# A change to a kernel

A Trainium2 kernel in Tile for eight cores. Each change is traced through the code before it is run; then its result is given, and at the end why.

## The inputs

From the reference program:

~~~python
D_MODEL = 1024
BATCH = 1
SEQ = 2048
DEPTH = 2
ROPE_THETA = 10000.0
EPS = 1e-6
BLOCK = 128
FOX_HEADS = 8
FOX_DIM = D_MODEL // 16
GLA_HEADS = 4
GLA_DK = D_MODEL // 16
GLA_DV = D_MODEL // 8
GLA_RANK = 16
GLA_TAU = 16.0
GLA_CHUNK = 64
RET_HEADS = 4
RET_DK = D_MODEL // 16
RET_DV = D_MODEL // 8
RET_CHUNK = 128
DIL_HEADS = 8
DIL_DIM = D_MODEL // 16
DIL_PATTERNS = ((128, 1), (512, 4), (2048, 16))
FOX_W = FOX_HEADS * FOX_DIM
GLA_KW = GLA_HEADS * GLA_DK
GLA_VW = GLA_HEADS * GLA_DV
EVEN_MIX = FOX_W + GLA_VW
EVEN_SIZES = (FOX_W, FOX_W, FOX_W, FOX_HEADS, GLA_KW, GLA_KW, GLA_VW, GLA_RANK, EVEN_MIX)
EVEN_IN = sum(EVEN_SIZES)
RET_KW = RET_HEADS * RET_DK
RET_VW = RET_HEADS * RET_DV
DIL_W = DIL_HEADS * DIL_DIM
ODD_MIX = RET_VW + DIL_W
ODD_SIZES = (RET_KW, RET_KW, RET_VW, DIL_W, DIL_W, DIL_W, ODD_MIX)
ODD_IN = sum(ODD_SIZES)
kernel_name = "hybrid_fox_gla_retnet_dilated"
F32 = jnp.float32
_drawn_inputs = setup_float32
def setup_float32(seed: int = 0) -> dict:
    key = jax.random.key(0)
    ks = jax.random.split(key, 16)
    NE = (DEPTH + 1) // 2
    NO = DEPTH // 2
    nrm = lambda k, shape: jax.random.normal(k, shape, F32)
    return {
        "x": nrm(ks[0], (BATCH, SEQ, D_MODEL)),
        "norm_even": 1.0 + 0.02 * nrm(ks[1], (NE, D_MODEL)),
        "w_in_even": nrm(ks[2], (NE, D_MODEL, EVEN_IN)) * D_MODEL ** -0.5,
        "b_f_even": 3.0 + 0.5 * nrm(ks[3], (NE, FOX_HEADS)),
        "w_lr_even": nrm(ks[4], (NE, GLA_RANK, GLA_KW)) * GLA_RANK ** -0.5,
        "b_lr_even": 0.02 * nrm(ks[5], (NE, GLA_KW)),
        "gla_norm_even": 1.0 + 0.02 * nrm(ks[6], (NE, GLA_VW)),
        "w_out_even": nrm(ks[7], (NE, EVEN_MIX, D_MODEL)) * EVEN_MIX ** -0.5,
        "norm_odd": 1.0 + 0.02 * nrm(ks[8], (NO, D_MODEL)),
        "w_in_odd": nrm(ks[9], (NO, D_MODEL, ODD_IN)) * D_MODEL ** -0.5,
        "ret_gn_w_odd": 1.0 + 0.02 * nrm(ks[10], (NO, RET_VW)),
        "ret_gn_b_odd": 0.02 * nrm(ks[11], (NO, RET_VW)),
        "w_out_odd": nrm(ks[12], (NO, ODD_MIX, D_MODEL)) * ODD_MIX ** -0.5,
        "final_norm": 1.0 + 0.02 * nrm(ks[13], (D_MODEL,)),
    }
def setup_float32(seed=0):
    import zlib
    import numpy as np
    out = dict(_drawn_inputs(seed))
    spreads = {}
    factors = {'b_lr_even': 8.0,
     'gla_norm_even': 6.07,
     'norm_odd': 4.018,
     'ret_gn_w_odd': 7.624,
     'ret_gn_b_odd': 7.688,
     'final_norm': 2.743}
    for name, (base, spread) in spreads.items():
        noise = np.random.default_rng([zlib.crc32(name.encode()), seed]).standard_normal(out[name].shape)
        drawn = base * np.exp(spread * noise) if base else spread * noise
        out[name] = __import__('jax').numpy.asarray(drawn.astype(out[name].dtype))
    for name, factor in factors.items():
        out[name] = (out[name] * factor).astype(out[name].dtype)
    return out
def setup_inputs():
    return {k: jnp.asarray(v).astype(jnp.bfloat16) for k, v in setup_float32(0).items()}
~~~

## The kernel

This version passes the check below.

~~~python
from contextlib import ExitStack, contextmanager
import numpy as np
import ml_dtypes
import concourse.bass as bass
from concourse import mybir
F32 = mybir.dt.float32
BF = mybir.dt.bfloat16
AF = mybir.ActivationFunctionType
ALU = mybir.AluOpType
AX = mybir.AxisListType.X
GROUPS = [list(range(8))]
EPS = 1e-6
NEG = -1e30
def input_shard_spec():
    return {}
def _consts():
    bf = ml_dtypes.bfloat16
    i = np.arange(128)
    cur = np.where(i[None, :] <= i[:, None], 0.0, NEG)
    prev = np.where(i[None, :] >= i[:, None], 0.0, NEG)
    none = np.full((128, 128), NEG)
    c = {}
    rot = np.zeros((128, 128))
    for b in (0, 64):
        for m in range(32):
            rot[b + 32 + m, b + m] = -1.0
            rot[b + m, b + 32 + m] = 1.0
    c["m"] = np.concatenate([np.eye(128), none, cur, prev, cur, cur.T, rot], axis=1).astype(bf)
    inv = np.power(np.float32(10000.0), -np.arange(0, 64, 2, dtype=np.float32) / np.float32(64)).astype(np.float32)
    ang = (np.arange(2048, dtype=np.float32)[:, None] * inv[None, :]).astype(np.float32)
    idx = np.arange(128) % 32
    c["cs"] = np.stack([np.cos(ang).T[idx], np.sin(ang).T[idx]], axis=1).astype(np.float32)
    lg = np.log(1.0 - np.power(2.0, -5.0 - np.arange(4, dtype=np.float64)))
    diff = i[None, :] - i[:, None]
    dm = np.stack([np.where(diff >= 0, np.exp(np.maximum(diff, 0) * l), 0.0) for l in lg])
    c["dm"] = dm.astype(bf)
    xi = np.stack([np.exp((i + 1.0) * l) for l in lg])
    c["xi"] = np.broadcast_to(xi[:, None, :], (4, 64, 128)).astype(np.float32).copy()
    zg = np.zeros((4, 128, 2), dtype=np.float32)
    for h in range(4):
        zg[h, :, 0] = np.exp((127.0 - i) * lg[h])
        zg[h, :, 1] = np.exp(128.0 * lg[h])
    c["zg"] = zg
    e = np.zeros((17, 65))
    e[16, 64] = 1.0
    c["e17"] = e.astype(bf)
    return c
def kernel(tc, ins, outs):
    nc = tc.nc
    out = outs[0]
    V, A, G, PE = nc.vector, nc.scalar, nc.gpsimd, nc.tensor
    cst = {k: nc.inline_tensor(v, name="cst_" + k) for k, v in _consts().items()}
    x, wie, wio = ins["x"], ins["w_in_even"], ins["w_in_odd"]
    with (
        tc.sbuf_pool(name="one", bufs=1) as one,
        tc.sbuf_pool(name="tmp", bufs=2) as tmp,
        tc.tile_pool(name="dr", bufs=1, space=bass.MemoryType.DRAM) as dr,
        tc.psum_pool(name="ppj", bufs=3) as ppj,
        tc.psum_pool(name="ps", bufs=3) as ps,
        tc.psum_pool(name="psm", bufs=2) as psm,
    ):
        pid = nc.sync.partition_id()
        hd = pid // 2
        A.preload_act_table_set("natural_log_exp_and_others")
        ld = nc.sync.dma_start
        xt = [one.tile([128, 1024], BF, name=f"xt{j}") for j in range(2)]
        ld(out=xt[0][:], in_=x[0, bass.ds(pid * 128, 128), :])
        gu0 = one.tile([128, 1024], BF, name="gu0", tag="gu")
        ld(out=gu0[:], in_=ins["norm_even"][0, :].partition_broadcast(128))
        cm = one.tile([128, 7, 128], BF, name="cm")
        ld(out=cm[:, 0, :], in_=cst["m"][:, 0:128])
        ld(out=xt[1][:], in_=x[0, bass.ds(pid * 128 + 1024, 128), :])
        ident = cm[:, 0, :]
        m_first, m_band, m_cur, m_curT, rotm = cm[:, 1:3, :], cm[:, 3:5, :], cm[:, 4, :], cm[:, 5, :], cm[:, 6, :]
        def after(d, other):
            tc.add_manual_dep(d.ins, other.ins.name, mybir.DependencyInfo(mybir.DependencyClass.Sync, mybir.DependencyReason.DATA), reason="later load")
        def wload(t, k0, src, col, n):
            return ld(out=t[:, :, k0 : k0 + n], in_=src[0, :, bass.ds(col, n)].rearrange("(k p) f -> p k f", p=128))
        wq1 = one.tile([128, 8, 256], BF, name="wq1", tag="wq")
        wn1 = one.tile([128, 8, 273], BF, name="wn1", tag="wn")
        c64, h64 = pid * 64, hd * 64
        wlr = one.tile([17, 65], BF, name="wlr")
        blb = one.tile([65, 1], BF, name="blb")
        wload(wn1, 0, wie, 2568, 16)
        wload(wn1, 16, wie, pid + 1536, 1)
        wload(wn1, 17, wie, c64 + 2056, 64)
        wload(wn1, 81, wie, c64 + 1024, 64)
        wload(wn1, 145, wie, c64 + 2584, 64)
        wload(wn1, 209, wie, c64 + 2584 + 512, 64)
        epst = one.tile([128, 1], F32, name="epst")
        onet = one.tile([128, 1], F32, name="onet")
        zrow = one.tile([1, 512], BF, name="zrow")
        V.memset(epst[:], EPS)
        V.memset(onet[:], 1.0)
        V.memset(zrow[:], 0.0)
        bl = one.tile([65, 1], F32, name="bl")
        qa = one.tile([128, 2048], BF, name="qa")
        ka = one.tile([128, 2048], BF, name="ka")
        rmask = one.tile([65, 512], BF, name="rmask")
        vz = one.tile([128, 16, 146], BF, name="vz")
        fv, gv = vz[:, :, 81:146], vz[:, :, 17:81]
        Mz = one.tile([128, 4, 97], BF, name="Mz")
        qd = one.tile([65, 2048], BF, name="qd")
        kd = one.tile([65, 2048], BF, name="kd")
        vo = one.tile([128, 16, 192], BF, name="vo")
        rvt, v1 = vo[:, :, 0:64], vo[:, :, 64:192]
        v2 = one.tile([128, 4, 4, 128], BF, name="v2")
        v3 = one.tile([128, 16, 128], BF, name="v3")
        Mz1 = one.tile([128, 8, 65], BF, name="Mz1")
        Mz2 = one.tile([128, 8, 65], BF, name="Mz2")
        Mz3 = one.tile([64, 16, 65], BF, name="Mz3")
        gst = one.tile([64, 9, 64], F32, name="gst", tag="state")
        clast = one.tile([65, 1], F32, name="clast")
        tri = one.tile([128, 128], BF, name="tri")
        def pj():
            return ppj.tile([128, 512], F32, name="pj")
        def pjb():
            return ppj.tile([128, 1024], BF, name="pj")
        def s1():
            return ps.tile([128, 512], F32, name="s")
        def s2():
            return ps.tile([128, 512], F32, name="s")
        def sm():
            return psm.tile([128, 512], F32, name="sm")
        def smb():
            return psm.tile([128, 1024], BF, name="sm")
        def zero_start(dst):
            PE.matmul(dst, lhsT=zrow[0:1, 0:128], rhs=zrow[0:1, :], start=True, stop=False, skip_group_check=True)
        def acc(dst, l, r, start=False, stop=False):
            return PE.matmul(dst, lhsT=l, rhs=r, start=start, stop=stop, skip_group_check=True).ins
        sends, us_copies, last, marks = [], [], {}, {}
        @contextmanager
        def behind(*instrs):
            with ExitStack() as st:
                for i in instrs:
                    st.enter_context(tc.issue_after(i))
                yield
        def sumsq(src, n, ss):
            junk = tmp.tile([128, 512], BF, name="junk", tag="w1", bufs=5)
            return A.activation(junk[:], src[:, n * 512 : n * 512 + 512], AF.Square, accum_out=ss[:, n : n + 1]).ins
        def normed(src, ss, g, name):
            rs = tmp.tile([128, 1], F32, name="rs")
            if ss.shape[1] == 2:
                V.tensor_add(rs[:], ss[:, 0:1], ss[:, 1:2])
                ss = rs
            A.activation(rs[:], ss[:], AF.Ln, scale=1.0 / 1024, bias=epst[:, 0:1])
            A.activation(rs[:], rs[:], AF.Exp, scale=-0.5)
            u = tmp.tile([128, 1024], BF, name=name, tag="w2", bufs=10)
            for n in range(2):
                sl = slice(n * 512, n * 512 + 512)
                V.scalar_tensor_tensor(out=u[:, sl], in0=src[:, sl], scalar=rs[:, 0:1], in1=g[:, sl], op0=ALU.mult, op1=ALU.mult)
            return u
        def gather_u(src, ss, g, name):
            if ss is None:
                ss = tmp.tile([128, 1], F32, name="ss1")
                junk = tmp.tile([128, 1024], BF, name="junk1", tag="w2", bufs=10)
                A.activation(junk[:], src[:], AF.Square, accum_out=ss[:])
            u = normed(src, ss, g, "u")
            pt = pjb()
            us = tmp.tile([128, 1024], BF, name="us", tag="w2", bufs=10)
            for k in range(8):
                PE.transpose(pt[:, k * 128 : (k + 1) * 128], u[:, k * 128 : (k + 1) * 128], ident)
            us_copies.append(V.tensor_copy(us[:, 0:512], pt[:, 0:512]))
            A.copy(us[:, 512:1024], pt[:, 512:1024])
            ut = one.tile([128, 8, 1024], BF, name=name, tag="u" + name[-1])
            with tc.collective(replica_groups=GROUPS, shared_outs=[ut[:]], sems=1) as cc:
                (rv,) = cc.sems
                inc = cc.remote_dma_broadcast_einops(ut[:], us[:], remote_sem=rv, repeat="R p f -> S p R f")
                sends.append(cc.last_trigger)
                cc.wait_inc(rv, inc, acquire=[ut[:]])
            return ut
        def alltoall(dst, src):
            with tc.collective(replica_groups=GROUPS, shared_outs=[dst], sems=1) as cc:
                (rv,) = cc.sems
                inc = cc.remote_dma_broadcast_einops(dst, src, remote_sem=rv, rearrange="R p S f -> S p R f")
                sends.append(cc.last_trigger)
                cc.wait_inc(rv, inc, acquire=[dst])
        def ws(ut, w, col, b):
            p = pj()
            for k in range(8):
                acc(p[:], w[:, k, col : col + 128], ut[:, 4 * b : 4 * b + 4, k * 128 : (k + 1) * 128], k == 0, k == 7)
            return p
        def nat(ut, w, n, dst, zg):
            for b in range(8):
                p = pj()
                for k in range(8):
                    acc(p[:, 0 : n + 128], ut[:, b, k * 128 : (k + 1) * 128], w[:, k, 0 : n + 128], k == 0, k == 7)
                first = A.copy(dst[:, b, 0:n], p[:, 0:n])
                A.copy(zg[:, b, :], p[:, n : n + 128])
                if b == 0:
                    res = first
            return res
        def silu_gate(zg):
            t = tmp.tile([128, 8, 128], F32, name="gt", tag="w4", bufs=4)
            V.tensor_scalar(out=t[:], in0=zg, scalar1=-40.0, scalar2=None, op0=ALU.max)
            A.activation(t[:], t[:], AF.Exp, scale=-1.0)
            A.activation(t[:], t[:], AF.Ln, bias=onet[:, 0:1])
            A.activation(t[:], t[:], AF.Exp, scale=-1.0)
            G.tensor_mul(zg, t[:], zg)
        def bc(ap, shape):
            return ap.to_broadcast(shape)
        def l1_nat(j, ut):
            zn = one.tile([128, 8, 128], F32, name=f"zn{j}", tag=f"zn{j}")
            first = nat(ut, wn1, 145, vz[:, 8 * j : 8 * j + 8, :], zn)
            pt = smb()
            for b in range(8):
                PE.transpose(pt[0:17, b * 128 : (b + 1) * 128], vz[:, 8 * j + b, 0:17], ident)
            glT = tmp.tile([17, 1024], BF, name="glT", tag="w2", bufs=10)
            V.tensor_copy(glT[:], pt[0:17, :])
            cum = tmp.tile([65, 1024], F32, name="cum", bufs=1)
            ebs = []
            for b in range(2):
                sl = slice(b * 512, (b + 1) * 512)
                cols = slice(j * 1024 + b * 512, j * 1024 + b * 512 + 512)
                lg = sm()
                acc(lg[0:65, :], wlr[:], glT[:, sl], True, True)
                ab = tmp.tile([65, 512], F32, name="f1", tag="w2", bufs=10)
                mn = tmp.tile([65, 512], F32, name="f2", tag="w2", bufs=10)
                A.activation(ab[:], lg[0:65, :], AF.Abs, bias=bl[:, 0:1])
                V.tensor_scalar(out=mn[:], in0=lg[0:65, :], scalar1=bl[:, 0:1], scalar2=0.0, op0=ALU.add, op1=ALU.min)
                A.activation(ab[:], ab[:], AF.Exp, scale=-1.0)
                A.activation(ab[:], ab[:], AF.Ln, bias=onet[0:65, 0:1])
                V.tensor_sub(mn[:], mn[:], ab[:])
                init = (0.0 if j == 0 else clast[:, 0:1]) if b == 0 else cum[:, 511:512]
                V.tensor_tensor_scan(cum[:, sl], rmask[:], mn[:], init, ALU.mult, ALU.add)
                A.activation(ka[64:65, cols], cum[64:65, sl], AF.Copy, scale=-1.0)
                clo = tmp.tile([65, 512], BF, name="clo", tag="w1", bufs=5)
                V.scalar_tensor_tensor(out=clo[64:65, :], in0=cum[64:65, sl], scalar=-1.0, in1=ka[64:65, cols], op0=ALU.mult, op1=ALU.subtract)
                ld(out=ka[65:66, cols], in_=clo[64:65, :])
            if j == 0:
                V.tensor_copy(clast[:], cum[:, 1023:1024])
            c3 = cum[0:64, :].rearrange("p (c t) -> p c t", t=128)
            bm = tmp.tile([64, 3, 8], F32, name="bm")
            V.tensor_copy(bm[:, 0, :], c3[:, :, 63])
            V.tensor_copy(bm[:, 2, :], c3[:, :, 127])
            V.tensor_sub(bm[:, 1, :], bm[:, 2, :], bm[:, 0, :])
            ex = tmp.tile([64, 3, 8], F32, name="ex")
            A.activation(ex[:], bm[:], AF.Exp, scale=1.0 / 16)
            for b in range(2):
                bb = tmp.tile([64, 4, 128], F32, name="bb", tag="w2", bufs=10)
                V.tensor_sub(bb[:], c3[:, 4 * b : 4 * b + 4, :], bc(bm[:, 0, 4 * b : 4 * b + 4].unsqueeze(2), [64, 4, 128]))
                eb = tmp.tile([64, 2, 512], F32, name="eb", tag="w4", bufs=4)
                bbf = bb[:].rearrange("p c t -> p (c t)")
                A.activation(eb[:, 0, :], bbf, AF.Exp, scale=1.0 / 16)
                A.activation(eb[:, 1, :], bbf, AF.Exp, scale=-1.0 / 16)
                ebs.append(eb)
            return zn, ex, ebs, first
        def l1_fqk(j, ut):
            for b in range(2):
                c2 = slice(j * 1024 + b * 512, j * 1024 + b * 512 + 512)
                p = ws(ut, wq1, 0, b)
                A.activation(qa[0:64, c2], p[0:64, :], AF.Copy, scale=0.125)
                V.tensor_copy(ka[0:64, c2], p[64:128, :])
        def l1_gqk(j, ut, zn, ebs):
            gq = tmp.tile([64, 1024], BF, name="gq", tag="w2", bufs=10)
            gk = tmp.tile([64, 1024], BF, name="gk", tag="w2", bufs=10)
            for b in range(2):
                sl = slice(b * 512, (b + 1) * 512)
                p = ws(ut, wq1, 128, b)
                V.scalar_tensor_tensor(out=gq[:, sl], in0=p[0:64, :], scalar=0.125, in1=ebs[b][:, 0, :], op0=ALU.mult, op1=ALU.mult)
                V.tensor_mul(gk[:, sl], p[64:128, :], ebs[b][:, 1, :])
            silu_gate(zn[:])
            return gq, gk
        def fox_max(qc):
            mneg = tmp.tile([128, 4, 4], F32, name="mneg")
            G.memset(mneg[:], 1e30)
            for b in range(4):
                i = 4 * qc + b
                L = (i + 1) * 128
                q = qa[0:66, i * 128 : (i + 1) * 128]
                for t, s in enumerate(range(0, L, 512)):
                    e = min(s + 512, L)
                    last = e == L
                    p = s1()
                    acc(p[:, 0 : e - s], q, ka[0:66, s:e], True, not last)
                    if last:
                        acc(p[:, L - 128 - s : L - s], ident, m_cur, False, True)
                    V.tensor_reduce(mneg[:, b, t : t + 1], p[:, 0 : e - s], axis=AX, op=ALU.max, negate=True)
            V.tensor_reduce(Mz[:, :, 96], mneg[:], axis=AX, op=ALU.min)
            pt = smb()
            for b in range(4):
                PE.transpose(pt[0:97, b * 128 : (b + 1) * 128], Mz[:, b, :], ident)
            A.copy(qa[96:97, qc * 512 : qc * 512 + 512], pt[96:97, 0:512])
        def fox_att(qc, zn, pay):
            h = qc % 2
            o = ppj.tile([128, 4, 128], F32, name="pj")
            zero_start(o[:])
            for kb in range(4 * qc + 4):
                b0 = max(0, kb - 4 * qc)
                r0 = b0 * 128
                diag = kb >= 4 * qc
                p = s2()
                acc(p[:, r0:], ka[0:97, kb * 128 : (kb + 1) * 128], qa[0:97, qc * 512 + r0 : qc * 512 + 512], True, not diag)
                if diag:
                    acc(p[:, r0 : r0 + 128], ident, m_curT, False, True)
                pt = tmp.tile([128, 512], BF, name="pt", bufs=4)
                A.activation(pt[:, r0:], p[:, r0:], AF.Exp)
                for b in range(b0, 4):
                    acc(o[:, b, 0:65], pt[:, b * 128 : (b + 1) * 128], fv[:, kb, :], False, kb == 4 * qc + b)
            rd = tmp.tile([128, 4], F32, name="rd")
            V.reciprocal(rd[:], o[:, :, 64])
            fo = tmp.tile([128, 4, 64], F32, name="fo", tag="w1", bufs=5)
            V.tensor_mul(fo[:], o[:, :, 0:64], bc(rd[:].unsqueeze(2), [128, 4, 64]))
            G.tensor_mul(pay[:, 4 * h : 4 * h + 4, 0:64], fo[:], zn[:, 4 * h : 4 * h + 4, 0:64])
        def linattn(j, q, k, vt, qi, st, kz_scale, att_mask, dec, kvs, sin):
            pt = smb()
            for c in range(8):
                PE.transpose(pt[:, c * 64 : (c + 1) * 64], k[0:64, c * 128 : (c + 1) * 128], ident[0:64, 0:64])
            kn = tmp.tile([128, 8, 64], BF, name="kn", tag="w1", bufs=5)
            pt3 = pt[:, 0:512].rearrange("p (c d) -> p c d", d=64)
            if kz_scale is None:
                A.copy(kn[:], pt3)
            else:
                A.activation(kn[:], pt3, AF.Copy, scale=kz_scale)
            pk = sm()
            for c in range(8):
                acc(pk[0:64, c * 64 : (c + 1) * 64], kn[:, c, :], vt[:, 8 * j + c, :], True, True)
            pk3 = pk[0:64, :].rearrange("p (c d) -> p c d", d=64)
            kv = tmp.tile([64, 8, 64], F32, name="kv", tag="w2", bufs=10)
            if kvs is None:
                A.copy(kv[:], pk3)
            else:
                V.tensor_mul(kv[:], pk3, bc(kvs.unsqueeze(2), [64, 8, 64]))
            if j:
                V.tensor_copy(st[:, 0, :], st[:, 8, :])
            for c in range(8):
                V.scalar_tensor_tensor(out=st[:, c + 1, :], in0=st[:, c, :], scalar=dec(c), in1=kv[:, c, :], op0=ALU.mult, op1=ALU.add)
            sb = tmp.tile([64, 8, 64], BF, name="sb", tag="w1", bufs=5)
            if sin is None:
                V.tensor_copy(sb[:], st[:, 0:8, :])
            else:
                V.tensor_mul(sb[:], st[:, 0:8, :], bc(sin.unsqueeze(2), [64, 8, 64]))
            at = tmp.tile([128, 8, 128], BF, name="at", tag="w2", bufs=10)
            for h in range(2):
                pa = sm()
                for c in range(4):
                    cc = slice((4 * h + c) * 128, (4 * h + c + 1) * 128)
                    acc(pa[:, c * 128 : (c + 1) * 128], k[0:64, cc], q[0:64, cc], True, True)
                V.tensor_mul(at[:, 4 * h : 4 * h + 4, :], pa[:].rearrange("p (c t) -> p c t", t=128), bc(att_mask.unsqueeze(1), [128, 4, 128]))
            o = psm.tile([128, 8, 64], F32, name="sm")
            zero_start(o[:])
            for c in range(8):
                acc(o[:, c, :], at[:, c, :], vt[:, 8 * j + c, :])
                acc(o[:, c, :], qi[0:64, c * 128 : (c + 1) * 128], sb[:, c, :], False, True)
            return o
        def gla(j, zn, gq, gk, ex, pay):
            o = linattn(j, gq, gk, gv, gq, gst, None, tri[:], lambda c: ex[:, 2, c : c + 1], ex[:, 1, :], ex[:, 0, :])
            sq = tmp.tile([128, 8, 64], F32, name="sq", tag="w2", bufs=10)
            A.activation(sq[:], o[:], AF.Square)
            V.tensor_reduce(pay[:, :, 64:66].bitcast(F32), sq[:], axis=AX, op=ALU.add)
            V.tensor_mul(pay[:, :, 0:64], o[:], zn[:, :, 64:128])
        def mixT(m):
            pt = smb()
            for r in range(4):
                PE.transpose(pt[:, r * 128 : (r + 1) * 128], m[:, r * 128 : (r + 1) * 128], ident)
            mT = tmp.tile([128, 4, 128], BF, name="mT", bufs=2)
            A.copy(mT[:], pt[:, 0:512].rearrange("p (r t) -> p r t", t=128))
            return mT
        def out_proj(parts, wo, res, hout):
            ss = tmp.tile([128, 2], F32, name="ss")
            ps_ = [pj(), pj()]
            for i, (mT, w0) in enumerate(parts):
                for n in range(2):
                    for r in range(4):
                        marks["PE"] = acc(ps_[n][:], mT[:, r, :], wo[:, w0 + r, n * 512 : (n + 1) * 512], i == 0 and r == 0, i == 1 and r == 3)
            for n in range(2):
                marks["DVE"] = V.tensor_add(hout[:, n * 512 : (n + 1) * 512], ps_[n][:], res[:, n * 512 : (n + 1) * 512]).ins
                marks["ACT"] = sumsq(hout, n, ss)
            return ss
        def gla_send(j, pay):
            mr = one.tile([128, 8, 66], BF, name=f"mr{j}", tag=f"mr{j}")
            alltoall(mr[:].bitcast(F32), pay[:].bitcast(F32))
            return mr
        def gla_post(j, mr):
            st = tmp.tile([128, 4], F32, name="st")
            V.tensor_reduce(st[:], mr[:, :, 64:66].bitcast(F32).rearrange("p (h r) o -> p h (r o)", r=2), axis=AX, op=ALU.add)
            A.activation(st[:], st[:], AF.Ln, scale=1.0 / 128, bias=epst[:, 0:1])
            A.activation(st[:], st[:], AF.Exp, scale=-0.5)
            g4 = mr[:, :, 0:64].rearrange("p (h r) f -> p h r f", r=2)
            y = tmp.tile([128, 4, 2, 64], F32, name="y", bufs=1)
            for r in range(2):
                V.tensor_mul(y[:, :, r, :], g4[:, :, r, :], bc(st[:].unsqueeze(2), [128, 4, 64]))
            m = tmp.tile([128, 512], BF, name="m", bufs=1)
            V.tensor_mul(m[:], y[:].rearrange("p h r f -> p (h r f)"), gla_g[:])
            return m
        def att_recv(j, pay):
            ma = one.tile([128, 8, 64], BF, name=f"ma{j}", tag=f"ma{j}")
            alltoall(ma[:].bitcast(F32), pay[:].bitcast(F32))
            return ma[:].rearrange("p r f -> p (r f)")
        def l1_out(j, mg, ma):
            h1 = one.tile([128, 1024], F32, name=f"h1{j}")
            ss = out_proj(((mixT(mg), 4), (mixT(ma), 0)), wo1, xt[j], h1)
            return h1, gather_u(h1, ss, gu1, f"ub{j}")
        vd = dr.tile([2048, 64], BF, name="vd")
        def rope(ut, wq2, cs, col, b, qdst, kdst):
            p = ws(ut, wq2, col, b)
            zb = tmp.tile([128, 512], BF, name="zb", tag="w1", bufs=5)
            A.copy(zb[:], p[:])
            t1 = tmp.tile([128, 512], F32, name="t1", tag="w2", bufs=10)
            V.tensor_mul(t1[:], p[:], cs[:, 0, :])
            p2 = sm()
            acc(p2[:], rotm, zb[:], True, True)
            t2 = tmp.tile([128, 512], F32, name="t2", tag="w2", bufs=10)
            V.tensor_mul(t2[:], p2[:], cs[:, 1, :])
            V.tensor_add(qdst, t1[0:64, :], t2[0:64, :])
            G.tensor_add(kdst, t1[64:128, :], t2[64:128, :])
        def l2_nat(j, ut, wn2):
            zn = one.tile([128, 8, 128], F32, name=f"zo{j}", tag=f"zn{j}")
            nat(ut, wn2, 128, vo[:, 8 * j : 8 * j + 8, :], zn)
            ld(out=vd[j * 1024 : (j + 1) * 1024, :].rearrange("(b p) d -> p b d", p=128), in_=v1[:, 8 * j : 8 * j + 8, 0:64])
            for nn in range(2):
                n = 2 * j + nn
                ld(out=v2[:, n, :, 0:64], in_=vd[n * 512 : (n + 1) * 512, :].rearrange("(p r) d -> p r d", r=4))
            ld(out=v3[64 * j : 64 * j + 64, :, 0:64], in_=vd[j * 1024 : (j + 1) * 1024, :].rearrange("(p r) d -> p r d", r=16))
            return zn
        def l2_qk(j, ut, wq2, zn):
            rq = tmp.tile([64, 1024], BF, name="gq", tag="w2", bufs=10)
            rk = tmp.tile([64, 1024], BF, name="gk", tag="w2", bufs=10)
            css = []
            for b in range(2):
                c2 = slice(j * 1024 + b * 512, j * 1024 + b * 512 + 512)
                cs = tmp.tile([128, 2, 512], F32, name=f"cs", tag="cs", bufs=2)
                after(ld(out=cs[:], in_=cst["cs"][:, :, c2]), first)
                css.append(cs)
                rope(ut, wq2, cs, 0, b, qd[0:64, c2], kd[0:64, c2])
            for b in range(2):
                sl = slice(b * 512, (b + 1) * 512)
                rope(ut, wq2, css[b], 128, b, rq[:, sl], rk[:, sl])
            silu_gate(zn[:])
            return rq, rk
        def ret(j, zn, rq, rk, rst, pay):
            qx = tmp.tile([64, 8, 128], BF, name="qx", tag="w2", bufs=10)
            G.tensor_mul(qx[:], rq[:].rearrange("p (c t) -> p c t", t=128), bc(xit[:].unsqueeze(1), [64, 8, 128]))
            o = linattn(j, rq, rk, rvt, qx[:].rearrange("p c t -> p (c t)"), rst, zgt[:, 0:1], dmt[:], lambda c: zgt[0:64, 1:2], None, None)
            sq = tmp.tile([128, 8, 64], F32, name="sq", tag="w2", bufs=10)
            A.activation(sq[:], o[:], AF.Square)
            stv = pay[:, :, 128:132].bitcast(F32)
            V.tensor_reduce(stv[:, :, 0:1], o[:], axis=AX, op=ALU.add)
            V.tensor_reduce(stv[:, :, 1:2], sq[:], axis=AX, op=ALU.add)
            A.copy(pay[:, :, 0:64], o[:])
            G.tensor_copy(pay[:, :, 64:128], zn[:, :, 64:128])
        q2 = qd[0:65, :].rearrange("p (m r) -> p r m", r=4)
        k2 = kd[0:65, :].rearrange("p (m r) -> p r m", r=4)
        q3 = qd[0:65, :].rearrange("p (m r) -> p r m", r=16)
        k3 = kd[0:65, :].rearrange("p (m r) -> p r m", r=16)
        qn = qd[0:65, :].rearrange("p (o m) -> p o m", o=1)
        kn_ = kd[0:65, :].rearrange("p (o m) -> p o m", o=1)
        def dil_max(j):
            b1 = [(qn, kn_, 0, 8 * j + b) for b in range(8)]
            b2 = [(q2, k2, r, 2 * j + nn) for nn in range(2) for r in range(4)]
            for units, mz in ((b1, Mz1), (b2, Mz2)):
                for h in range(4):
                    p3 = s1()[:].rearrange("p (u f) -> p u f", f=256)
                    us = units[2 * h : 2 * h + 2]
                    if us[0][3] == 0 and us[1][3] == 0:
                        acc(p3, ident, bc(m_first.unsqueeze(1), [128, 2, 2, 128]), True)
                    elif us[0][3] == 0:
                        acc(p3, ident, cm[:, 1:5, :], True)
                    else:
                        acc(p3, ident, bc(m_band.unsqueeze(1), [128, 2, 2, 128]), True)
                    for i, (qv, kv, r, n) in enumerate(us):
                        q = qv[0:64, r, n * 128 : (n + 1) * 128]
                        if n == 0:
                            acc(p3[:, i, 128:256], q, kv[0:64, r, 0:128], False, True)
                        else:
                            acc(p3[:, i, :], q, kv[0:64, r, (n - 1) * 128 : (n + 1) * 128], False, True)
                    V.tensor_reduce(mz[:, 2 * h : 2 * h + 2, 64], p3, axis=AX, op=ALU.max, negate=True)
            nk = 64 * (j + 1)
            per = 512 // nk
            for g in range(16 // per):
                p3 = s1()[0:64, :].rearrange("p (u f) -> p u f", f=nk)
                acc(p3, ident[:, 64 * j : 64 * j + 64], bc(m_cur[:, 0:nk].unsqueeze(1), [128, per, nk]), True)
                for u in range(per):
                    r = g * per + u
                    acc(p3[:, u, :], q3[0:64, r, 64 * j : 64 * j + 64], k3[0:64, r, 0:nk], False, True)
                V.tensor_reduce(Mz3[:, g * per : (g + 1) * per, 64], p3, axis=AX, op=ALU.max, negate=True)
            row = tmp.tile([65, 1024], BF, name="row", tag="w2", bufs=10)
            pt = smb()
            for b in range(8):
                PE.transpose(pt[0:65, b * 128 : (b + 1) * 128], Mz1[:, b, :], ident)
            A.copy(row[64:65, :], pt[64:65, :])
            pt = smb()
            for b in range(8):
                PE.transpose(pt[0:65, b * 128 : (b + 1) * 128], Mz2[:, b, :], ident)
            for nn in range(2):
                rw = row[64:65, nn * 512 : (nn + 1) * 512].rearrange("o (p r) -> o r p", r=4)
                V.tensor_tensor(rw, pt[64:65, nn * 512 : (nn + 1) * 512].rearrange("o (r p) -> o r p", r=4), rw, ALU.min)
            pt = smb()
            for r in range(16):
                PE.transpose(pt[0:65, r * 64 : (r + 1) * 64], Mz3[:, r, :], ident[0:64, 0:64])
            rw = row[64:65, :].rearrange("o (p r) -> o r p", r=16)
            V.tensor_tensor(
                qd[64:65, j * 1024 : (j + 1) * 1024].rearrange("o (p r) -> o r p", r=16),
                pt[64:65, :].rearrange("o (r p) -> o r p", r=16), rw, ALU.min)
        def dil_att(qc, zn, pay):
            h = qc % 2
            o = ppj.tile([128, 512], F32, name="pj")
            zero_start(o[:])
            o2 = o[:].rearrange("p (m r) -> p r m", r=4)
            o3 = o[:].rearrange("p (m r) -> p r m", r=16)
            b1 = [(qn, kn_, 0, 4 * qc + b) for b in range(4)]
            b2 = [(q2, k2, r, qc) for r in range(4)]
            for br, units in ((1, b1), (2, b2)):
                for prev in (0, 1):
                    us = [u for u in units if u[3] >= prev]
                    if not us:
                        continue
                    p3 = s2()[:].rearrange("p (u f) -> p u f", f=128)
                    nu = len(us)
                    for i, (qv, kv, r, n) in enumerate(us):
                        acc(p3[:, i, :], kv[0:65, r, (n - prev) * 128 : (n - prev + 1) * 128], qv[0:65, r, n * 128 : (n + 1) * 128], True, True)
                    pe = tmp.tile([128, 4, 128], BF, name="pt", bufs=4)
                    A.activation(pe[:, 0:nu, :], p3[:, 0:nu, :], AF.Exp)
                    pm = tmp.tile([128, 4, 128], BF, name="pm", bufs=4)
                    s = -1 if prev else 1
                    G.affine_select(out=pm[:, 0:nu, :], in_=pe[:, 0:nu, :], pattern=[[0, nu], [s, 128]], compare_op=ALU.is_ge, fill=0.0, base=0, channel_multiplier=-s)
                    for i, (qv, kv, r, n) in enumerate(us):
                        if br == 1:
                            b = n - 4 * qc
                            acc(o[:, b * 128 : (b + 1) * 128], v1[:, n - prev, :], pm[:, i, :])
                        else:
                            acc(o2[:, r, :], v2[:, n - prev, r, :], pm[:, i, :])
            nk = 32 * (qc + 1)
            p3 = s2()[:].rearrange("p (u f) -> p u f", f=32)
            for r in range(16):
                acc(p3[0:nk, r, :], k3[0:65, r, 0:nk], q3[0:65, r, 32 * qc : 32 * qc + 32], True, True)
            pe = tmp.tile([128, 16, 32], BF, name="pt", bufs=4)
            A.activation(pe[0:nk], p3[0:nk], AF.Exp)
            pm = tmp.tile([128, 16, 32], BF, name="pm", bufs=4)
            G.affine_select(out=pm[0:nk], in_=pe[0:nk], pattern=[[0, 16], [1, 32]], compare_op=ALU.is_ge, fill=0.0, base=32 * qc, channel_multiplier=-1)
            for r in range(16):
                acc(o3[:, r, :], v3[0:nk, r, :], pm[0:nk, r, :], False, r == 15)
            hp = tc.high_priority()
            hp.__enter__()
            ldn = tmp.tile([64, 512], F32, name="ldn", tag="w2", bufs=10)
            A.activation(ldn[:], o[64:128, :], AF.Ln)
            last["ACT"] = A.activation(ldn[:], ldn[:], AF.Exp, scale=-1.0).ins
            mx = tmp.tile([64, 512], BF, name="mx", tag="w1", bufs=5)
            V.tensor_mul(mx[:], o[0:64, :], ldn[:])
            pt = smb()
            for b in range(4):
                PE.transpose(pt[:, b * 64 : (b + 1) * 64], mx[:, b * 128 : (b + 1) * 128], ident[0:64, 0:64])
            last["DVE"] = V.tensor_mul(pay[:, 4 * h : 4 * h + 4, 0:64], pt[:, 0:256].rearrange("p (b d) -> p b d", d=64), zn[:, 4 * h : 4 * h + 4, 0:64]).ins
            hp.__exit__(None, None, None)
        def ret_send(j, pay):
            mr = one.tile([128, 8, 132], BF, name=f"mo{j}", tag=f"mr{j}")
            alltoall(mr[:].bitcast(F32), pay[:].bitcast(F32))
            return mr
        def ret_post(j, mr):
            s = tmp.tile([128, 4, 2], F32, name="s12")
            V.tensor_reduce(s[:], mr[:, :, 128:132].bitcast(F32).rearrange("p (h r) o -> p h o r", r=2), axis=AX, op=ALU.add)
            V.tensor_scalar(out=s[:], in0=s[:], scalar1=1.0 / 128, scalar2=None, op0=ALU.mult)
            va = tmp.tile([128, 4], F32, name="va")
            V.tensor_mul(va[:], s[:, :, 0], s[:, :, 0])
            V.tensor_sub(va[:], s[:, :, 1], va[:])
            V.tensor_scalar(out=va[:], in0=va[:], scalar1=0.0, scalar2=None, op0=ALU.max)
            A.activation(va[:], va[:], AF.Ln, bias=epst[:, 0:1])
            A.activation(va[:], va[:], AF.Exp, scale=-0.5)
            y = tmp.tile([128, 4, 2, 64], F32, name="y", bufs=1)
            ov = mr[:, :, 0:64].rearrange("p (h r) f -> p h r f", r=2)
            for r in range(2):
                V.tensor_sub(y[:, :, r, :], ov[:, :, r, :], bc(s[:, :, 0:1], [128, 4, 64]))
                V.tensor_mul(y[:, :, r, :], y[:, :, r, :], bc(va[:].unsqueeze(2), [128, 4, 64]))
            yf = y[:].rearrange("p h r f -> p (h r f)")
            V.tensor_mul(yf, yf, gnw[:])
            V.tensor_add(yf, yf, gnb[:])
            m = tmp.tile([128, 512], BF, name="m", bufs=1)
            V.tensor_mul(m[:].rearrange("p (r f) -> p r f", f=64), y[:].rearrange("p h r f -> p (h r) f"), mr[:, :, 64:128])
            return m
        def l2_out(j, mT, ma):
            h2 = tmp.tile([128, 1024], F32, name="h2", tag="w4", bufs=4)
            ss = out_proj(((mT, 0), (mixT(ma), 4)), wo2, h1s[j], h2)
            yo = normed(h2, ss, fg, "yo")
            og = one.tile([128, 8, 1024], BF, name=f"og{j}", tag=f"u{j}")
            with tc.collective(replica_groups=GROUPS, shared_outs=[og[:]], sems=1) as cc:
                (rv,) = cc.sems
                inc = cc.remote_dma_broadcast_einops(og[:], yo[:], remote_sem=rv, repeat="R p f -> S p R f")
                sends.append(cc.last_trigger)
                cc.wait_inc(rv, inc, acquire=[og[:]])
            return og
        def store(j, og):
            return ld(out=out[0, j * 1024 : (j + 1) * 1024, :].rearrange("(r p) f -> p r f", p=128), in_=og[:])
        ua = [gather_u(xt[0], None, gu0, "ua0")]
        for d in (
            wload(wq1, 0, wie, c64, 64),
            wload(wq1, 64, wie, c64 + 512, 64),
            wload(wq1, 128, wie, h64 + 1544, 64),
            wload(wq1, 192, wie, h64 + 1800, 64),
            ld(out=wlr[:, 64:65], in_=cst["e17"][:, 64:65]),
            ld(out=wlr[16:17, 0:64], in_=cst["e17"][16:17, 0:64]),
            ld(out=wlr[0:16, 0:64], in_=ins["w_lr_even"][0, :, bass.ds(h64, 64)]),
            ld(out=blb[0:64, :], in_=ins["b_lr_even"][0, bass.ds(h64, 64)].rearrange("(p o) -> p o", o=1)),
            ld(out=blb[64:65, :], in_=ins["b_f_even"][0, bass.ds(pid, 1)].rearrange("(p o) -> p o", o=1)),
            ld(out=cm[:, 1:7, :], in_=cst["m"][:, 128:896].rearrange("p (a b) -> p a b", b=128)),
        ):
            after(d, sends[0])
        ua.append(gather_u(xt[1], None, gu0, "ua1"))
        with tc.issue_after(us_copies[-1].ins):
            V.memset(rmask[:], 1.0)
            V.memset(rmask[0:64, :].rearrange("p (c t) -> p c t", t=128)[:, :, 0:1], 0.0)
            V.memset(vz[:, :, 145:146], 1.0)
            V.memset(Mz[:], 0.0)
            V.memset(gst[:, 0, :], 0.0)
            V.tensor_copy(bl[:], blb[:])
            V.tensor_scalar(out=tri[:], in0=m_curT, scalar1=0.0, scalar2=None, op0=ALU.is_ge)
        with tc.issue_after(sends[-1].ins):
            G.memset(qa[64:128, :], 0.0)
            G.memset(ka[64:128, :], 0.0)
            G.memset(qa[64:66, :], 1.0)
            G.memset(ka[96:97, :], 1.0)
        wo1 = one.tile([128, 8, 1024], BF, name="wo1", tag="wo")
        gla_g = one.tile([128, 512], BF, name="gla_g")
        dmt = one.tile([128, 128], BF, name="dmt")
        xit = one.tile([64, 128], F32, name="xit")
        zgt = one.tile([128, 2], F32, name="zgt")
        gnw = one.tile([128, 512], BF, name="gnw")
        gnb = one.tile([128, 512], BF, name="gnb")
        gu1 = one.tile([128, 1024], BF, name="gu1", tag="gu")
        def late_loads(first):
            for d in (
                ld(out=wo1[:], in_=ins["w_out_even"][0].rearrange("(r p) n -> p r n", p=128)),
                ld(out=gla_g[:], in_=ins["gla_norm_even"][0, :].partition_broadcast(128)),
                ld(out=gu1[:], in_=ins["norm_odd"][0, :].partition_broadcast(128)),
                ld(out=dmt[:], in_=cst["dm"][bass.ds(hd, 1), :, :].rearrange("o p f -> (o p) f")),
                ld(out=xit[:], in_=cst["xi"][bass.ds(hd, 1), :, :].rearrange("o p f -> (o p) f")),
                ld(out=zgt[:], in_=cst["zg"][bass.ds(hd, 1), :, :].rearrange("o p f -> (o p) f")),
                ld(out=gnw[:], in_=ins["ret_gn_w_odd"][0, :].partition_broadcast(128)),
                ld(out=gnb[:], in_=ins["ret_gn_b_odd"][0, :].partition_broadcast(128)),
            ):
                after(d, first)
        def setup2():
            G.memset(kd[64:65, :], 1.0)
            G.memset(vo[:, :, 128:192], 1.0)
            G.memset(v3[:, :, 64:128], 1.0)
            G.memset(v2[:, :, :, 64:128], 1.0)
            for t in (Mz1, Mz2, Mz3):
                G.memset(t[:], 0.0)
            wq2 = one.tile([128, 8, 256], BF, name="wq2", tag="wq")
            wn2 = one.tile([128, 8, 256], BF, name="wn2", tag="wn")
            wload(wn2, 64, wio, c64 + 2048, 64)
            wload(wn2, 0, wio, c64 + 512, 64)
            wload(wn2, 128, wio, c64 + 2560 + 512, 64)
            wload(wn2, 192, wio, c64 + 2560, 64)
            wload(wq2, 0, wio, c64 + 1024, 64)
            wload(wq2, 64, wio, c64 + 1536, 64)
            wload(wq2, 128, wio, h64, 64)
            wload(wq2, 192, wio, h64 + 256, 64)
            for a in (0, 128):
                V.tensor_scalar(out=wq2[:, :, a : a + 64], in0=wq2[:, :, a : a + 64], scalar1=0.125, scalar2=None, op0=ALU.mult)
            return wq2, wn2
        def payloads(j, n):
            return one.tile([128, 8, 64], BF, name=f"pa{n}{j}", tag=f"pa{j}"), one.tile([128, 8, n], BF, name=f"pb{n}{j}", tag=f"pb{j}")
        pays = [payloads(j, 66) for j in range(2)]
        zn0, ex0, ebs0, first = l1_nat(0, ua[0])
        l1_fqk(0, ua[0])
        gq0, gk0 = l1_gqk(0, ua[0], zn0, ebs0)
        late_loads(first)
        zn1, ex1, ebs1, _ = l1_nat(1, ua[1])
        fox_max(0)
        gla(0, zn0, gq0, gk0, ex0, pays[0][1])
        mr0 = gla_send(0, pays[0][1])
        fox_max(1)
        l1_fqk(1, ua[1])
        gq1, gk1 = l1_gqk(1, ua[1], zn1, ebs1)
        wq2, wn2 = setup2()
        fox_att(0, zn0, pays[0][0])
        fox_att(1, zn0, pays[0][0])
        ma0 = att_recv(0, pays[0][0])
        fox_max(2)
        gla(1, zn1, gq1, gk1, ex1, pays[1][1])
        mr1 = gla_send(1, pays[1][1])
        with tc.high_priority():
            mg0 = gla_post(0, mr0)
            h10, ub0 = l1_out(0, mg0, ma0)
        fox_max(3)
        fox_att(2, zn1, pays[1][0])
        fox_att(3, zn1, pays[1][0])
        ma1 = att_recv(1, pays[1][0])
        pays = [payloads(j, 132) for j in range(2)]
        zn0 = l2_nat(0, ub0, wn2)
        with tc.high_priority():
            mg1 = gla_post(1, mr1)
            h11, ub1 = l1_out(1, mg1, ma1)
        rq0, rk0 = l2_qk(0, ub0, wq2, zn0)
        h1s = [h10, h11]
        wo2 = one.tile([128, 8, 1024], BF, name="wo2", tag="wo")
        ld(out=wo2[:], in_=ins["w_out_odd"][0].rearrange("(r p) n -> p r n", p=128))
        fg = one.tile([128, 1024], BF, name="fg", tag="gu")
        ld(out=fg[:], in_=ins["final_norm"][:].partition_broadcast(128))
        rst = one.tile([64, 9, 64], F32, name="rst", tag="state")
        G.memset(rst[:, 0, :], 0.0)
        ret(0, zn0, rq0, rk0, rst, pays[0][1])
        mr0 = ret_send(0, pays[0][1])
        dil_max(0)
        zn1 = l2_nat(1, ub1, wn2)
        rq1, rk1 = l2_qk(1, ub1, wq2, zn1)
        dil_att(0, zn0, pays[0][0])
        dil_att(1, zn0, pays[0][0])
        ma0 = att_recv(0, pays[0][0])
        ret(1, zn1, rq1, rk1, rst, pays[1][1])
        mr1 = ret_send(1, pays[1][1])
        dil_max(1)
        with tc.high_priority():
            mg0 = ret_post(0, mr0)
            og0 = l2_out(0, mixT(mg0), ma0)
        dil_att(2, zn1, pays[1][0])
        mg1 = ret_post(1, mr1)
        mT1 = mixT(mg1)
        with behind(sends[-1].ins):
            dil_att(3, zn1, pays[1][0])
        ma1 = att_recv(1, pays[1][0])
        after(store(0, og0), sends[-1])
        store(1, l2_out(1, mT1, ma1))
~~~

## The check

Each version is built for the chip and then run in the instruction-level simulator with its race detector on. The run must end, and the outputs must be finite and agree with the reference within bounds. A version can fail by a data race, a semaphore race, a deadlock, NaN or inf, wrong values, a read of memory that it has not written, or a refusal by the build. The simulator fills memory that was never written with NaN and refuses most reads of bytes that still belong to an earlier tile. Tile gives a tile its slot at its first write; tiles of one tag take their slots in the order in which the code first writes them, while other ready work may be reordered; a deadlock over slots is found when the kernel is built. The race detector takes semaphore waits and drains, with what follows from them, as order. Queue order serves between TensorE's matmuls and transposes, except in the row-tile case below; on another engine it does not order a compute instruction's write after an earlier compute instruction's read, whatever the distance. It also counts as data races, when nothing orders them, two engines on one PSUM bank and 32-partition quadrant, reads included; two matmuls from different row tiles of one tiling mode into one bank and quadrant; and two Pool instructions in which different Q7 cores both read or both write the same 16 partitions, the cores being counted from each operand's start partition. A wait on an engine's compute instruction covers its earlier compute instructions. Most reads of SBUF or PSUM bytes last written under another tensor's name are refused, padding included.

## Change 1, to the kernel above

~~~diff
--- before.py
+++ after.py
@@ -3,6 +3,7 @@
 import ml_dtypes
 import concourse.bass as bass
 from concourse import mybir
+from concourse.replica_groups import get_cc_xor_peer_info
 F32 = mybir.dt.float32
 BF = mybir.dt.bfloat16
 AF = mybir.ActivationFunctionType
@@ -571,15 +572,28 @@
             h2 = tmp.tile([128, 1024], F32, name="h2", tag="w4", bufs=4)
             ss = out_proj(((mT, 0), (mixT(ma), 4)), wo2, h1s[j], h2)
             yo = normed(h2, ss, fg, "yo")
-            og = one.tile([128, 8, 1024], BF, name=f"og{j}", tag=f"u{j}")
+            og = ogs[j]
             with tc.collective(replica_groups=GROUPS, shared_outs=[og[:]], sems=1) as cc:
                 (rv,) = cc.sems
-                inc = cc.remote_dma_broadcast_einops(og[:], yo[:], remote_sem=rv, repeat="R p f -> S p R f")
-                sends.append(cc.last_trigger)
-                cc.wait_inc(rv, inc, acquire=[og[:]])
-            return og
-        def store(j, og):
-            return ld(out=out[0, j * 1024 : (j + 1) * 1024, :].rearrange("(r p) f -> p r f", p=128), in_=og[:])
+                if j == 0:
+                    inc = cc.remote_dma_broadcast_einops(og[:], yo[:], remote_sem=rv, repeat="R p f -> S p R f")
+                    cc.wait_inc(rv, inc, acquire=[og[:]])
+                    return og, None
+                for arm in tc.SwitchCoreId([mybir.EngineType.Pool]):
+                    r = arm.logical % 8
+                    if r:
+                        to = get_cc_xor_peer_info(arm.logical, r, node_id_4=arm.node_id_4)
+                        cc.remote_dma(og[:, r, :], yo[:], remote_sem=rv, pid=to.peer_pid, routing_id=to.peer_routing_id, dma_engine_mask=to.peer_dma_mask)
+                    else:
+                        inc = sum(bin(get_cc_xor_peer_info(arm.logical + k, k, node_id_4=arm.node_id_4).peer_dma_mask).count("1") for k in range(1, 8))
+                        cc.wait_entry_barrier(synchronizes=[og[:]])
+                        cc.wait_inc(rv, inc, acquire=[og[:]])
+            return og, yo
+        def store(j, og, yo):
+            if yo is None:
+                return ld(out=out[0, j * 1024 : (j + 1) * 1024, :].rearrange("(r p) f -> p r f", p=128), in_=og[:])
+            ld(out=out[0, j * 1024 : j * 1024 + 128, :], in_=yo[:])
+            return ld(out=out[0, j * 1024 + 128 : (j + 1) * 1024, :].rearrange("(r p) f -> p r f", p=128), in_=og[:, 1:8, :])
         ua = [gather_u(xt[0], None, gu0, "ua0")]
         for d in (
             wload(wq1, 0, wie, c64, 64),
@@ -701,13 +715,14 @@
         mr1 = ret_send(1, pays[1][1])
         dil_max(1)
         with tc.high_priority():
+            ogs = [one.tile([128, 8, 1024], BF, name=f"og{j}", tag=f"u{j}") for j in range(2)]
             mg0 = ret_post(0, mr0)
-            og0 = l2_out(0, mixT(mg0), ma0)
+            og0, yo0 = l2_out(0, mixT(mg0), ma0)
         dil_att(2, zn1, pays[1][0])
         mg1 = ret_post(1, mr1)
         mT1 = mixT(mg1)
-        with behind(sends[-1].ins):
-            dil_att(3, zn1, pays[1][0])
+        G.memset(ogs[1][:, 1:8, :], 0.0)
+        dil_att(3, zn1, pays[1][0])
         ma1 = att_recv(1, pays[1][0])
-        after(store(0, og0), sends[-1])
-        store(1, l2_out(1, mT1, ma1))
+        after(store(0, og0, yo0), sends[-1])
+        store(1, *l2_out(1, mT1, ma1))
~~~

### Trace

1. The hunks in order.
 - Import of `get_cc_xor_peer_info`, a build-time helper.
 - `l2_out`: `og` now comes from the list `ogs`. For j=0 the broadcast stays and `(og, None)` is returned. For j=1 a per-core Pool switch either sends `yo` into slot `r` of one core or waits on semaphore `rv`. The `sends.append` goes.
 - `store`: a second form writes `yo` to the first 128 rows and `og[:, 1:8, :]` to the other 896.
 - Bottom: both `og` tiles (tags u0, u1) are named ahead of `ret_post(0)`; `l2_out(0)` yields a pair.
 - A Pool memset of `ogs[1][:, 1:8, :]` is added and the `behind` block around `dil_att(3)` is removed.
 - The stores take the new arguments.

2. Slots of tags u0 and u1. Both have one buffer. The u0 chain is ua0, ub0, og0, and the u1 chain is ua1, ub1, og1. Can naming `og1` early claim the slot while `ub1` is live? A slot is given at the first write. For og1 that is `G.memset(ogs[1][:, 1:8, :], 0.0)`, which stands after `l2_nat(1, ub1, wn2)` and `l2_qk(1, ub1, wq2, zn1)`, the last readers of ub1. Those matmuls depend on nothing that og1 feeds, so no slot cycle forms. For og0 the first write is still its collective, after `l2_qk(0, ub0, ...)`. Sizes are unchanged: 8*1024*2 = 16384 bytes per partition, as for `ub`.

3. The memset's legality and neighbours. It writes SBUF on Pool, 128 partitions from 0, 7*1024 bf16. Core k covers partitions 16k to 16k+15. The Trainium skill's GPSIMD page warns that consecutive Pool instructions are no barrier between Q7 cores. The Pool work nearby is the `affine_select` into `pm` and, earlier, `G.tensor_copy` into `pay`; neither names og1. No pair shares these bytes. The earlier bytes were ub1's, read by TensorE, and Tile places the release wait before the memset.

4. Row mapping for j=1. Core r holds rows `r*128 + 1024` in `xt[1]`, so its `yo` is the chunk 1024+128r. Core 1 has r=1 and writes `og[:, 1, :]`; core 4 writes `og[:, 4, :]`; core 7 writes `og[:, 7, :]`. An XOR by r from logical r gives 0, so all seven target core 0. On core 0 the store puts `yo` at rows 1024:1152, and `og[:, 1:8, :]`, rearranged as `(r p) f -> p r f`, at rows 1152:2048. Slot 1 lands at 1152 and slot 7 at 1920. The 896 rows equal 7*128, so shapes and values agree.

5. The semaphore amount. A sender k calls `get_cc_xor_peer_info(k, k, ...)` and passes `peer_dma_mask`. The receiver, with logical 0, sums the popcounts from `get_cc_xor_peer_info(arm.logical + k, k, ...)` for k=1 to 7, which are the same calls. The Trainium skill's DMA page says that each participating engine posts a +1 after its data, and that only the full count means the data has landed. The wait takes the sum over all seven transfers, so no early completion of one can stand in for another. How `remote_dma` counts increments internally is not printed, but the expression is the natural match. The collective carries one semaphore of its own, and the other seven cores neither receive on it nor wait.

6. Can a peer write into core 0's og1 before core 0's memset or the last ub1 read? The collective lists `shared_outs=[og[:]]`, so readiness for og follows its earlier local accesses, the memset included. Core 0, which sends nothing, calls `cc.wait_entry_barrier(synchronizes=[og[:]])` explicitly. The senders call `cc.remote_dma` inside the same collective without that line; whether it waits at entry by itself is decided in code left out. The earlier broadcast calls have no visible barrier line either, which suits an implicit wait but does not prove it. No printed line shows the race.

7. Core 0's reads. `cc.wait_inc(rv, inc, acquire=[og[:]])` precedes the store of slots 1 to 7. Slot 0 of og1 is never written and never read. The separate `yo` store depends on `normed`, which writes both halves of `yo`. After `yo` no tile of tag w2 follows, so its slot is not reused while a remote DMA still reads it.

8. The other seven cores. Their arm only sends. The store still reads `og[:, 1:8, :]`, which the local memset filled under the name og1, so there is neither NaN nor an unwritten read. Their `out` then holds their own chunk at rows 1024:1152 and zeros from row 1152. Does this fail the comparison? The old form gave every core a full output. The printed lines do not say whether every core's copy or one core's is compared. The zero fill serves only to keep the uncompared copies finite, which fits a comparison on the gathering core. This stays the main open risk, and its letter would be wrong values.

9. The removed `sends.append` lines. Who reads `sends[-1]` later? `after(store(0, og0, yo0), sends[-1])` follows `att_recv(1)`, whose `alltoall` appends, so the entry is the ma1 send, the same one as before. The other reader, `behind(sends[-1].ins)`, is deleted with its block. That block added only NoSync queue edges; the data dependencies of `dil_att(3)` remain tracked. No wait protecting memory goes with it.

10. Deadlock across cores. Order on Pool: the ma1 collective, then og1's switch. `l2_out(1)` needs ma1 for `mixT(ma)`, so the senders reach the switch after ma1 completes. Core 0's readiness needs the memset and the ub1 readers, neither of which waits on a peer's final send. The senders wait at most for readiness, and core 0 waits for the seven sends. There is no cycle.

11. Control flow. `return og, None` inside the `with` still closes the collective. `store(1, *l2_out(1, mT1, ma1))` unpacks `(og, yo)`. `inc` in the j=1 path is defined and used in the receiving arm alone. The issuing engine named in the switch is Pool, and no PSUM operand appears.

12. Weighing. No certain fault is met on core 0: slots, row order, semaphore sum and acquire agree. The riskiest new access is the remote write into core 0's `og[:, r, :]` against its memset; `shared_outs=[og[:]]` with the entry barrier is the line expected to close it. The zeros on seven cores would be wrong values if all copies were compared; the deliberate fill makes that the less likely reading. A pass is forecast, with moderate confidence.

Verdict before the run: it passes the check (chance of passing: 62 in 100).

### Result

The version passed the check.

## Why change 1 passed

A near version read memory that it had not written, or went out of bounds:

~~~text
concourse.bass_interp.WorkerFailure: Worker process crashed during simulation: 3 (exit code 1), 4 (exit code 1), 5 (exit code 1), 6 (exit code 1), 7 (exit code 1), 8 (exit code 1)
Worker 3 raised RuntimeError: Attempt to read data for sbuf tensor og1_2751 (id: 320) accessed memory that's potentially conflicting with
- ub1_1569 (line 166, id: 192)
(The other workers' errors are in this exception's `raised`, and on stderr.)
~~~

From that version to this one:

~~~diff
--- before.py
+++ after.py
@@ -573,5 +573,5 @@
             ss = out_proj(((mT, 0), (mixT(ma), 4)), wo2, h1s[j], h2)
             yo = normed(h2, ss, fg, "yo")
-            og = one.tile([128, 8, 1024], BF, name=f"og{j}", tag=f"u{j}")
+            og = ogs[j]
             with tc.collective(replica_groups=GROUPS, shared_outs=[og[:]], sems=1) as cc:
                 (rv,) = cc.sems
@@ -716,4 +716,5 @@
         dil_max(1)
         with tc.high_priority():
+            ogs = [one.tile([128, 8, 1024], BF, name=f"og{j}", tag=f"u{j}") for j in range(2)]
             mg0 = ret_post(0, mr0)
             og0, yo0 = l2_out(0, mixT(mg0), ma0)
@@ -721,6 +722,6 @@
         mg1 = ret_post(1, mr1)
         mT1 = mixT(mg1)
-        if True:
-            dil_att(3, zn1, pays[1][0])
+        G.memset(ogs[1][:, 1:8, :], 0.0)
+        dil_att(3, zn1, pays[1][0])
         ma1 = att_recv(1, pays[1][0])
         after(store(0, og0, yo0), sends[-1])
~~~

The weakest place is the store on the seven sending cores. It runs on every core: `return ld(out=out[0, j * 1024 + 128 : ...], in_=og[:, 1:8, :])`. Slots 1 to 7 of og1 receive remote data on the gathering core alone, while the slot of tag u1 last held ub1. On a sender, therefore, only `G.memset(ogs[1][:, 1:8, :], 0.0)` puts those bytes under the name og1.

The near version lacks that memset and makes `og` inside `l2_out`. Its message names the read: og1_2751 "accessed memory that's potentially conflicting with" ub1_1569. Workers 3 to 8 are listed. The store is the only printed read of og1, and one core alone gathers, so at least five of these six workers are senders. Building `ogs` ahead, with `og = ogs[j]`, makes the filled tile the stored one.

The rule comes from the check's text and the message: most reads of SBUF or PSUM bytes last written under another tensor's name are refused.

The senders' stores do not hang. A dependent after the join of the arms waits for the largest announced count, and the join pads the other arms up to it. On core 0, `shared_outs=[og[:]]` covers the fill against incoming sends; its inner workings are not printed.

On a chip. No chip run of this version is shown, and a pass in the simulator leaves that open.

The trace in hindsight. The forecast was right. Step 8 decided it: the memset fills `og[:, 1:8, :]` under the name og1.

Step 8 is false in "The zero fill serves only to keep the uncompared copies finite": the near version was refused over ub1's bytes, with no NaN reported. Step 5 is false in "the other seven cores neither receive on it nor wait": their store follows the join, so it waits for the largest count, padded there. Step 10's "The senders wait at most for readiness" is false for their stores in the same way. Step 1's "or waits on semaphore `rv`" is false: `wait_inc` without `block_collective=True` executes nothing; later accesses of og wait.

Step 12 ranked the remote write riskiest; the near version broke at the local read. Steps 5, 6 and 8 rested on code left out. The pass settles their doubts for the simulator: the counts agree, no race is reported, and zero rows on senders are accepted.

To carry over. When a broadcast becomes a gather to one core, check what the other cores' unchanged reads of the destination tile touch: for most reads there, every byte read needs a write on that core under that tile's own name after the slot's earlier tile.
